# A change to a kernel

A Trainium2 kernel in Tile. Each change is traced through the code before it is run; then its result is given, and at the end why.

## The inputs

From the reference program:

~~~python
D_MODEL = 1024
BATCH = 1
SEQ = 256
DEPTH = 1
N_MIXERS = 2
N_META = 16
POOL_WINDOWS = (2, 4, 8, 16)
POOL_GROUPS = len(POOL_WINDOWS)
POOL_GROUP_DIM = D_MODEL // POOL_GROUPS
MAX_WIN = max(POOL_WINDOWS)
HEAD_DIM = 64
N_HEADS = D_MODEL // HEAD_DIM
ATTN_BLOCK = 128
NEG_INF = -1e30
N_EXPERTS = 32
TOP_K = 4
D_EXPERT = D_MODEL
SWIGLU_LIMIT = 7.0
SWIGLU_ALPHA = 1.702
EXPERT_ROW_BLOCK = 256
DEEPNORM_ALPHA = (2 * DEPTH) ** 0.25
DEEPNORM_BETA = (8 * DEPTH) ** -0.25
LN_EPS = 1e-5
N_POOL_LAYERS = (DEPTH + N_MIXERS - 1) // N_MIXERS
N_FOX_LAYERS = DEPTH // N_MIXERS
kernel_name = 'hybrid_pool_fox_moe_deepnorm'
_drawn_inputs = setup_inputs
def setup_inputs(seed: int = 0) -> dict:
    key = jax.random.key(seed)
    ks = jax.random.split(key, 15)
    d, e, f, h = D_MODEL, N_EXPERTS, D_EXPERT, N_HEADS
    nrm = jax.random.normal
    x = nrm(ks[0], (BATCH, SEQ, d), jnp.float32)
    meta_tokens = nrm(ks[1], (N_META, d), jnp.float32)
    pool_w = nrm(ks[2], (N_POOL_LAYERS, POOL_GROUPS, POOL_GROUP_DIM, POOL_GROUP_DIM), jnp.float32) * (POOL_GROUP_DIM ** -0.5 * DEEPNORM_BETA)
    pool_scale = 1.0 + 0.02 * nrm(ks[3], (N_POOL_LAYERS, d), jnp.float32)
    col_scale = jnp.concatenate([jnp.ones((2 * d,), jnp.float32),
                                 jnp.full((d,), DEEPNORM_BETA, jnp.float32),
                                 jnp.ones((h,), jnp.float32)])
    attn_w_in = nrm(ks[4], (N_FOX_LAYERS, d, 3 * d + h), jnp.float32) * (d ** -0.5) * col_scale
    attn_b_f = jax.random.uniform(ks[5], (N_FOX_LAYERS, h), jnp.float32, minval=1.0, maxval=4.0)
    attn_w_out = nrm(ks[6], (N_FOX_LAYERS, d, d), jnp.float32) * (d ** -0.5 * DEEPNORM_BETA)
    ln_g = 1.0 + 0.02 * nrm(ks[7], (DEPTH, 2, d), jnp.float32)
    ln_b = 0.01 * nrm(ks[8], (DEPTH, 2, d), jnp.float32)
    router_w = nrm(ks[9], (DEPTH, d, e), jnp.float32) * (d ** -0.5)
    router_b = 0.01 * nrm(ks[10], (DEPTH, e), jnp.float32)
    w1 = nrm(ks[11], (DEPTH, e, d, 2 * f), jnp.float32) * (d ** -0.5)
    b1 = 0.01 * nrm(ks[12], (DEPTH, e, 2 * f), jnp.float32)
    w2 = nrm(ks[13], (DEPTH, e, f, d), jnp.float32) * (f ** -0.5 * DEEPNORM_BETA)
    b2 = 0.01 * nrm(ks[14], (DEPTH, e, d), jnp.float32)
    return {'x': x, 'meta_tokens': meta_tokens, 'pool_w': pool_w, 'pool_scale': pool_scale,
            'attn_w_in': attn_w_in, 'attn_b_f': attn_b_f, 'attn_w_out': attn_w_out,
            'ln_g': ln_g, 'ln_b': ln_b, 'router_w': router_w, 'router_b': router_b,
            'w1': w1, 'b1': b1, 'w2': w2, 'b2': b2}
def setup_inputs(seed=0):
    import zlib
    import numpy as np
    out = dict(_drawn_inputs(seed))
    spreads = {}
    factors = {'meta_tokens': 2.838,
     'pool_scale': 3.574,
     'router_b': 3.761,
     'b1': 8.0,
     'b2': 8.0,
     'ln_b': 2.736}
    for name, (base, spread) in spreads.items():
        noise = np.random.default_rng([zlib.crc32(name.encode()), seed]).standard_normal(out[name].shape)
        drawn = base * np.exp(spread * noise) if base else spread * noise
        out[name] = __import__('jax').numpy.asarray(drawn.astype(out[name].dtype))
    for name, factor in factors.items():
        out[name] = (out[name] * factor).astype(out[name].dtype)
    return out
~~~

## The kernel

This version passes the check below.

~~~python
from contextlib import ExitStack
import concourse.bass as bass
import concourse.tile as tile
from concourse import mybir
from concourse.bass import ds
from concourse.masks import make_identity
from concourse._compat import with_exitstack
F32 = mybir.dt.float32
BF16 = mybir.dt.bfloat16
I32 = mybir.dt.int32
U32 = mybir.dt.uint32
AF = mybir.ActivationFunctionType
ALU = mybir.AluOpType
AX = mybir.AxisListType
P = 128
D = 1024
SEQ = 256
NT = SEQ // P
N_META = 16
WINDOWS = (2, 4, 8, 16)
G = len(WINDOWS)
GD = D // G
E = 32
K = 4
CAP = 64
KC = D // P
LIMIT = 7.0
SWIGLU_ALPHA = 1.702
DN_ALPHA = 2.0 ** 0.25
EPS = 1e-5
W_BUFS = 4
WARM = 4
REST = 8
LEN = N_META + SEQ
AUX = 5 * KC + E + KC * E
@with_exitstack
def moe_trunk(ctx: ExitStack, tc: tile.TileContext, x, pool_w, aux_in, b1_in, w1, w2, w2_last, b2, out):
    nc = tc.nc
    const = ctx.enter_context(tc.tile_pool(name="const", bufs=1))
    small = ctx.enter_context(tc.tile_pool(name="small", bufs=2))
    mid = ctx.enter_context(tc.tile_pool(name="mid", bufs=2))
    wpool = ctx.enter_context(tc.tile_pool(name="wpool", bufs=W_BUFS))
    psum = ctx.enter_context(tc.tile_pool(name="psum", bufs=1, space=bass.MemoryType.PSUM))
    def bank(tag, bufs):
        return psum.tile([P, 512], F32, tag=tag, name=f"ps_{tag}", bufs=bufs)
    def bank_h():
        return bank("h", 2)
    turns = [0, 0]
    def bank_t(i=None):
        if i is None:
            i = turns[0] = 1 - turns[0]
        return bank(f"t{i}", 1)
    def bank_y():
        return bank("y", 1)
    def bank_o(i=None):
        if i is None:
            i = turns[1] = (turns[1] + 1) % 3
        return bank(f"o{i}", 1)
    ident = const.tile([P, P], F32, name="ident")
    make_identity(nc, ident)
    slots = const.tile([P, CAP], F32, name="slots")
    eids = const.tile([P, E], F32, name="eids")
    ones_f = const.tile([P, P], F32, name="ones_f")
    nc.vector.memset(ones_f, 1.0)
    eps_in = const.tile([P, 1], F32, name="eps_in")
    nc.vector.memset(eps_in, EPS / DN_ALPHA ** 2)
    eps_out = const.tile([P, 1], F32, name="eps_out")
    nc.vector.memset(eps_out, EPS)
    root = const.tile([P, 1], F32, name="root")
    ones_b = const.tile([P, P], BF16, name="ones_b")
    nc.vector.memset(ones_b, 1.0)
    before = const.tile([P, P], BF16, name="before")
    h = const.tile([P, NT, D], F32, name="h")
    b2r = const.tile([E + 1, D], F32, name="b2r")
    aux = const.tile([P, AUX], F32, name="aux")
    b1 = const.tile([P, 2 * KC * E], F32, name="b1")
    psT, g0T, b0T, g1T, b1nT = (aux[:, i * KC:(i + 1) * KC] for i in range(5))
    rb = aux[:, 5 * KC:5 * KC + E]
    rw = aux[:, 5 * KC + E:].rearrange("p (k e) -> p k e", e=E)
    b1T = b1.rearrange("p (c e u) -> p c e u", c=KC, u=2)
    gates = const.tile([P, NT, E], F32, name="gates")
    place = const.tile([P, NT, E], F32, name="place")
    over = const.tile([1, 1], I32, name="over")
    def spread(row, i, p):
        for k in range(4):
            spread.last = nc.tensor.matmul(p[:, k * P:(k + 1) * P], rhs=ident, start=True, stop=True,
                                           lhsT=row[:, 4 * i + k:4 * i + k + 1].to_broadcast([P, P]))
        return p
    def columns():
        return [mid.tile([P, KC // 2, 2 * CAP], F32, tag=f"xg{i}", name=f"xg{i}") for i in range(2)]
    def stats(st, z, i):
        nc.vector.bn_stats(st[:, i, :], z[i])
    def moments(z, mv, st=None):
        if st is None:
            st = small.tile([P, 2, 6], F32, name="ln_st")
            for i in range(2):
                stats(st, z, i)
        nc.vector.bn_aggr(mv, st)
    def rstd(mv, eps):
        v = small.tile([P, NT], F32, name="ln_v")
        y = small.tile([P, NT], F32, name="ln_y")
        a = small.tile([P, NT], F32, name="ln_a")
        rstd.root = nc.scalar.activation(a, mv[:, :, 1], AF.Sqrt, bias=eps)
        nc.vector.tensor_scalar(v, mv[:, :, 1], eps, -0.5, op0=ALU.add, op1=ALU.mult)
        nc.vector.reciprocal(y, a)
        nc.vector.tensor_mul(a, y, y)
        nc.vector.tensor_mul(a, a, v)
        nc.vector.scalar_tensor_tensor(y, a, 1.5, y, op0=ALU.add, op1=ALU.mult)
        return y
    def halves(t):
        return [t[:, i:i + 512] for i in range(0, D, 512)]
    def dispatch(places, d):
        for t in range(NT):
            nc.vector.tensor_tensor(d[:, t], slots.unsqueeze(1).to_broadcast([P, 2, CAP]),
                                    places[:, t].unsqueeze(2).to_broadcast([P, 2, CAP]), op=ALU.is_equal)
    def gather(d, xg, banks):
        n = KC // len(banks)
        for b, bank_b in enumerate(banks):
            p = bank_b()
            for k in range(b * n, (b + 1) * n):
                for t in range(NT):
                    nc.tensor.matmul(p[:, (k % n) * P:(k % n + 1) * P], lhsT=h[:, t, k * P:(k + 1) * P],
                                     rhs=d[:, t].rearrange("p i s -> p (i s)"), start=(t == 0), stop=(t == NT - 1))
            for k in range(b * n, (b + 1) * n):
                pk = p[:, (k % n) * P:(k % n + 1) * P]
                if k < 4:
                    gx = nc.scalar.activation(xg[0][:, k, :], pk, AF.Identity, scale=g0T[:, k:k + 1],
                                              bias=b0T[:, k:k + 1])
                else:
                    nc.vector.tensor_scalar(xg[1][:, k - 4, :], pk, g0T[:, k:k + 1], b0T[:, k:k + 1],
                                            op0=ALU.mult, op1=ALU.add)
        return gx
    g1_b = const.tile([P, D], F32, name="g1_b")
    b1_b = const.tile([P, D], F32, name="b1_b")
    xg0 = columns()
    d0 = mid.tile([P, NT, 2, CAP], F32, tag="disp", name="d0")
    with tc.tile_pool(name="pro", bufs=1) as pro:
        xT = pro.tile([P, KC, LEN], F32, name="xT")
        zT = xT[:, :, N_META:]
        pw = pro.tile([P, G, 2, GD], F32, name="pw")
        xv = x.rearrange("p (k s) -> p k s", k=KC)
        pv = pool_w.rearrange("p (g c d) -> p g c d", g=G, c=2)
        nc.sync.dma_start(out=aux, in_=aux_in)
        for i in (1, 0):
            nc.sync.dma_start(out=xT[:, 4 * i:4 * i + 4], in_=xv[:, 4 * i:4 * i + 4])
            nc.sync.dma_start(out=pw[:, 2 * i:2 * i + 2], in_=pv[:, 2 * i:2 * i + 2])
        nc.sync.dma_start(out=b1, in_=b1_in)
        nc.scalar.dma_start(out=b2r, in_=b2)
        diff = pro.tile([P, P], F32, name="diff")
        nc.gpsimd.iota(diff, pattern=[[1, P]], base=0, channel_multiplier=-1, allow_small_or_imprecise_dtypes=True)
        nc.gpsimd.iota(slots, pattern=[[1, CAP]], base=0, channel_multiplier=0, allow_small_or_imprecise_dtypes=True)
        nc.gpsimd.iota(eids, pattern=[[1, E]], base=0, channel_multiplier=0, allow_small_or_imprecise_dtypes=True)
        nc.vector.tensor_scalar(before, diff, 0.0, None, op0=ALU.is_gt)
        def warm(n, p):
            for _ in range(n):
                w = nc.tensor.matmul(p, lhsT=ones_f, rhs=ones_f.unsqueeze(1).to_broadcast([P, 4, P]),
                                     start=True, stop=True)
            return w
        w = warm(WARM, bank_t())
        nc.scalar.activation(root, eps_in, AF.Sqrt)
        rg = pro.tile([P, KC, 2 * E], F32, name="rg")
        minus = pro.tile([P, P], F32, name="minus")
        nc.vector.memset(minus, -1.0)
        nc.vector.tensor_tensor(rg[:, :, :E], rw, g0T.unsqueeze(2).to_broadcast([P, KC, E]), op=ALU.mult)
        nc.vector.tensor_tensor(rg[:, :, E:], rw, b0T.unsqueeze(2).to_broadcast([P, KC, E]), op=ALU.mult)
        pc = bank_y()
        with tc.issue_after(w.ins):
            for k in range(KC):
                w = nc.tensor.matmul(pc[:, :2 * E], lhsT=minus, rhs=rg[:, k, :], start=(k == 0), stop=(k == KC - 1))
        with tc.issue_after(w.ins):
            warm(2, bank_t())
        cg = pro.tile([P, 2 * E], F32, name="cg")
        nc.scalar.copy(cg, pc[:, :2 * E])
        psc = pro.tile([P, KC], F32, name="psc")
        for g, wd in enumerate(WINDOWS):
            nc.scalar.mul(psc[:, 2 * g:2 * g + 2], psT[:, 2 * g:2 * g + 2], 1.0 / (wd * DN_ALPHA))
        uT = pro.tile([P, G, 2, SEQ], F32, name="uT")
        def pool(g):
            wd = WINDOWS[g]
            v = xT[:, 2 * g:2 * g + 2]
            n, s = 1, v
            while 2 * n < wd:
                s2 = pro.tile([P, 2, LEN], F32, tag=f"s{n % 3}", name="s2")
                nc.vector.tensor_tensor(s2[:, :, 2 * n - 1:], s[:, :, 2 * n - 1:], s[:, :, n - 1:LEN - n], op=ALU.add)
                s, n = s2, 2 * n
            o, lo = uT[:, g], N_META
            if wd == 2:
                nc.vector.tensor_tensor(o, v[:, :, lo - 1:LEN - 1], v[:, :, lo:], op=ALU.subtract)
            else:
                nc.vector.tensor_tensor(o, s[:, :, lo:], s[:, :, lo - n:LEN - n], op=ALU.add)
                nc.vector.scalar_tensor_tensor(o, v[:, :, lo:], -float(wd), o, op0=ALU.mult, op1=ALU.add)
        def mix(g, p):
            for c2 in range(2):
                for c in range(2):
                    nc.tensor.matmul(p[:, c2 * SEQ:(c2 + 1) * SEQ], lhsT=pw[:, g, c, c2 * P:(c2 + 1) * P],
                                     rhs=uT[:, g, c, :], start=(c == 0), stop=(c == 1))
        def sum_up(g, p):
            for c2 in range(2):
                k = 2 * g + c2
                nc.vector.scalar_tensor_tensor(zT[:, k], p[:, c2 * SEQ:(c2 + 1) * SEQ], psc[:, k:k + 1], zT[:, k],
                                               op0=ALU.mult, op1=ALU.add)
        pz = {g: b() for g, b in ((3, bank_h), (2, bank_h), (1, lambda: bank_o(2)), (0, bank_y))}
        for g in (3, 2, 1, 0):
            pool(g)
            mix(g, pz[g])
            if g == 1:
                sum_up(3, pz[3])
        for g in (2, 1, 0):
            sum_up(g, pz[g])
        nc.vector.tensor_sub(cg[:, E:], rb, cg[:, E:])
        zs = [[bank_t() for _ in range(NT)], [bank_o(t) for t in range(NT)]]
        mv = pro.tile([P, NT, 2], F32, name="mv")
        sts = [pro.tile([P, 2, 6], F32, name=f"st{t}") for t in range(NT)]
        def turn(i):
            for t in range(NT):
                for k in range(4):
                    nc.tensor.transpose(zs[i][t][:, k * P:(k + 1) * P], zT[:, 4 * i + k, t * P:(t + 1) * P], ident)
                nc.vector.bn_stats(sts[t][:, i, :], zs[i][t])
        turn(1)
        pls = [bank_h() for _ in range(NT)]
        for t in range(NT):
            for k in range(4, KC):
                nc.tensor.matmul(pls[t][:, :E], lhsT=zT[:, k, t * P:(t + 1) * P], rhs=rg[:, k, :E],
                                 start=(k == 4), stop=False)
        turn(0)
        for t in range(NT):
            for k in range(4):
                nc.tensor.matmul(pls[t][:, :E], lhsT=zT[:, k, t * P:(t + 1) * P], rhs=rg[:, k, :E],
                                 start=False, stop=(k == 3))
        for t in range(NT):
            nc.vector.bn_aggr(mv[:, t, :], sts[t])
        rs = rstd(mv, eps_in)
        nmr = pro.tile([P, NT], F32, name="nmr")
        nc.vector.scalar_tensor_tensor(nmr, mv[:, :, 0], -1.0, rs, op0=ALU.mult, op1=ALU.mult)
        logits = pro.tile([P, NT, E], F32, name="logits")
        top_v = pro.tile([P, NT, 8], F32, name="top_v")
        top_i = pro.tile([P, NT, 8], U32, name="top_i")
        top_f = pro.tile([P, NT, 8], F32, name="top_f")
        neg = pro.tile([P, NT], F32, name="neg")
        ex = pro.tile([P, NT, K], F32, name="ex")
        exs = pro.tile([P, NT], F32, name="exs")
        eq = pro.tile([P, NT, K, E], F32, name="eq")
        mask = pro.tile([P, NT, E], F32, name="mask")
        mask_b = pro.tile([P, NT, E], BF16, name="mask_b")
        for t in range(NT):
            nc.vector.scalar_tensor_tensor(logits[:, t, :], cg[:, :E], mv[:, t, 0:1], pls[t][:, :E],
                                           op0=ALU.mult, op1=ALU.add)
            nc.vector.scalar_tensor_tensor(logits[:, t, :], logits[:, t, :], rs[:, t:t + 1], cg[:, E:],
                                           op0=ALU.mult, op1=ALU.add)
        for i in range(2):
            for t in range(NT):
                nc.scalar.activation(h[:, t, i * 512:(i + 1) * 512], zs[i][t], AF.Identity,
                                     scale=rs[:, t:t + 1], bias=nmr[:, t:t + 1])
        def last_row(row, dst):
            for i in range(2):
                nc.scalar.copy(dst[:, i * 512:(i + 1) * 512], spread(row, i, bank_y()))
        last_row(g1T, g1_b)
        with tc.issue_after(spread.last.ins):
            warm(1, bank_o(2))
        for t in range(NT):
            nc.vector.max(top_v[:, t, :], logits[:, t, :])
            nc.vector.max_index(top_i[:, t, :], top_v[:, t, :], logits[:, t, :])
        nc.vector.tensor_copy(top_f, top_i)
        for t in range(NT):
            nc.vector.tensor_tensor(eq[:, t], eids.unsqueeze(1).to_broadcast([P, K, E]),
                                    top_f[:, t, :K].unsqueeze(2).to_broadcast([P, K, E]), op=ALU.is_equal)
            nc.vector.tensor_reduce(mask[:, t, :], eq[:, t].rearrange("p k e -> p e k"), axis=AX.X, op=ALU.add)
        nc.vector.tensor_copy(mask_b, mask)
        pp = bank_o(2)
        nc.tensor.matmul(pp[:, 0:E], lhsT=before, rhs=mask_b[:, 0, :], start=True, stop=True)
        nc.tensor.matmul(pp[:, E:2 * E], lhsT=before, rhs=mask_b[:, 1, :], start=True, stop=False)
        nc.tensor.matmul(pp[:, E:2 * E], lhsT=ones_b, rhs=mask_b[:, 0, :], start=False, stop=True)
        nc.tensor.matmul(pp[0:1, 2 * E:3 * E], lhsT=ones_b[:, 0:1], rhs=mask_b[:, 0, :], start=True, stop=False)
        nc.tensor.matmul(pp[0:1, 2 * E:3 * E], lhsT=ones_b[:, 0:1], rhs=mask_b[:, 1, :], start=False, stop=True)
        nc.vector.scalar_tensor_tensor(place, pp[:, :2 * E].rearrange("p (t e) -> p t e", t=NT), 1.0, mask,
                                       op0=ALU.add, op1=ALU.mult)
        nc.vector.tensor_scalar_add(place, place, -1.0)
        dispatch(place[:, :, 0:2], d0)
        gx = gather(d0, xg0, (bank_t, bank_t, bank_o, bank_o))
        nc.vector.tensor_scalar_mul(neg, top_v[:, :, 0], -1.0)
        with tc.issue_after(gx.ins):
            for t in range(NT):
                nc.scalar.activation(ex[:, t, :], top_v[:, t, :K], AF.Exp, bias=neg[:, t:t + 1],
                                     accum_out=exs[:, t:t + 1])
        nc.vector.reciprocal(exs, exs)
        for t in range(NT):
            nc.vector.tensor_scalar_mul(ex[:, t, :], ex[:, t, :], exs[:, t:t + 1])
            nc.vector.tensor_mul(eq[:, t], eq[:, t], ex[:, t, :].unsqueeze(2).to_broadcast([P, K, E]))
            nc.vector.tensor_reduce(gates[:, t, :], eq[:, t].rearrange("p k e -> p e k"), axis=AX.X, op=ALU.add)
        most = small.tile([1, 1], F32, name="most")
        nc.vector.tensor_reduce(most, pp[0:1, 2 * E:3 * E], axis=AX.X, op=ALU.max)
        nc.vector.tensor_copy(over, most)
    work = ctx.enter_context(tc.tile_pool(name="work", bufs=1))
    acc = work.tile([P, NT, D], F32, name="acc")
    def load_w1(src, pieces=((0, 4), (0, 4))):
        v = src.rearrange("(i p j) f -> i p j f", p=P, j=4)
        ts = []
        for i, js in enumerate(pieces):
            wt = wpool.tile([P, 4, 2 * D], F32, tag="w", name="w1t")
            for j, j2 in zip(js, js[1:]):
                nc.sync.dma_start(out=wt[:, j:j2], in_=v[i][:, j:j2])
            ts.append(wt)
        return lambda k: ts[k // 4][:, k % 4, :]
    def load_w2(src, js=(0, KC)):
        v = src.rearrange("(p j) f -> p j f", j=KC)
        wt = wpool.tile([P, KC, D], F32, tag="w", name="w2t")
        for j, j2 in zip(js, js[1:]):
            nc.sync.dma_start(out=wt[:, j:j2], in_=v[:, j:j2])
        return lambda k: wt[:, k, :].rearrange("p (c o s) -> p o c s", c=2, o=2)
    def load_w2_halves():
        ts = wpool.tile([P, 2, KC, 512], F32, tag="w", name="w2h")
        for c, pieces in enumerate(((0, 4, 8), (0, 4, 6, 8))):
            for k, k2 in zip(pieces, pieces[1:]):
                nc.sync.dma_start(out=ts[:, c, k:k2], in_=w2_last[c, :, k:k2])
        return [ts[:, c] for c in range(2)]
    def dispatched(places):
        d = mid.tile([P, NT, 2, CAP], F32, tag="disp", name="disp")
        dispatch(places, d)
        return d
    def slot_rows(d, gate):
        dg = work.tile([P, NT, 2, CAP], F32, tag="dg", name="dg", bufs=1)
        nc.vector.tensor_mul(dg, d, gate.unsqueeze(3).to_broadcast([P, NT, 2, CAP]))
        s = work.tile([P, 2, SEQ], F32, tag="srow", name="srow", bufs=2)
        p = bank_t()
        for t in range(NT):
            nc.tensor.transpose(p[:, t * P:(t + 1) * P], dg[:, t].rearrange("p i s -> p (i s)"), ident)
        nc.scalar.copy(s[:, 0], p[:, :SEQ])
        nc.scalar.copy(s[:CAP, 1], p[CAP:, :SEQ])
        nc.scalar.copy(s[CAP:, 1], p[:CAP, :SEQ])
        return s
    def mlp_in(xcols, w1k):
        ph = [bank_h() for _ in range(2)]
        for k in range(KC):
            wk = w1k(k)
            for u in range(2):
                for hf in range(2):
                    last[k // 4] = nc.tensor.matmul(ph[u][hf * CAP:(hf + 1) * CAP], lhsT=xcols(k),
                                                    rhs=wk[:, u * D + hf * 512:u * D + (hf + 1) * 512],
                                                    start=(k == 0), stop=(k == KC - 1))
        return ph
    def swiglu(ph, bias, banks=(bank_t, bank_t)):
        pre = []
        for u in range(2):
            hs = work.tile([P, 512], F32, tag="hs", name="hs", bufs=3)
            nc.scalar.copy(hs, ph[u])
            pt = banks[u]()
            for j in range(4):
                nc.tensor.transpose(pt[:, j * P:(j + 1) * P], hs[:, j * P:(j + 1) * P], ident)
            a = work.tile([P, KC, CAP], F32, tag=f"a{u}", name=f"a{u}", bufs=1)
            nc.vector.tensor_add(a, pt.rearrange("p (c s) -> p c s", s=CAP),
                                 bias[:, :, u].unsqueeze(2).to_broadcast([P, KC, CAP]))
            pre.append(a)
        gate, up = pre
        nc.vector.tensor_scalar_min(gate, gate, LIMIT)
        sig = work.tile([P, KC, CAP], F32, tag="sig", name="sig", bufs=1)
        nc.scalar.activation(sig, gate, AF.Sigmoid, scale=SWIGLU_ALPHA)
        nc.vector.tensor_scalar(up, up, LIMIT, -LIMIT, op0=ALU.min, op1=ALU.max)
        nc.vector.tensor_mul(gate, gate, sig)
        act = work.tile([P, KC, CAP], F32, tag="act", name="act", bufs=2)
        nc.vector.scalar_tensor_tensor(act.rearrange("p c s -> p (c s)"), up.rearrange("p c s -> p (c s)"), 1.0,
                                       gate.rearrange("p c s -> p (c s)"), op0=ALU.add, op1=ALU.mult)
        return act
    def rows_of(o, i):
        r = (o ^ i) * CAP
        return slice(r, r + CAP)
    def out_evac(py, y, cols, i):
        for o in range(2):
            r = rows_of(o, i)
            if o:
                nc.scalar.copy(y[r, o, cols], py[o])
            else:
                nc.vector.tensor_copy(y[r, o, cols], py[o])
    def mlp_out(act, w2k, y, i, to=bank_y):
        p = to()
        py = [p[rows_of(o, i)] for o in range(2)]
        for n in range(KC):
            hf, j = divmod(n, 4)
            wk = w2k(n)
            for o in range(2):
                nc.tensor.matmul(py[o], lhsT=act[:, 2 * j + hf, :], rhs=wk[:, o],
                                 start=(n == 0), stop=(n == KC - 1))
        out_evac(py, y, slice(0, 512), i)
    def mlp_out_half(py, act, wt, ks):
        for n in ks:
            hf, j = divmod(n, 4)
            for o in range(2):
                nc.tensor.matmul(py[o], lhsT=act[:, 2 * j + hf, :], rhs=wt[:, n, o * 256:(o + 1) * 256],
                                 start=(n == 0), stop=(n == KC - 1))
    def outputs():
        return work.tile([P, 2, 512], F32, tag="y", name="y", bufs=2)
    def combine(y, s, first=False):
        for t in range(NT):
            for o in range(2):
                p = bank_o()
                nc.tensor.matmul(p, lhsT=s[:, o, t * P:(t + 1) * P], rhs=y[:, o, :], start=True, stop=True)
                a = acc[:, t, :].rearrange("p (c o s) -> p o c s", c=2, o=2)[:, o]
                pv = p.rearrange("p (c s) -> p c s", c=2)
                if first:
                    nc.vector.tensor_copy(a, pv)
                else:
                    nc.vector.tensor_add(a, a, pv)
    def add_rest():
        for i in range(2):
            sl = slice(i * 512, (i + 1) * 512)
            p = spread(g0T, i, bank_o())
            for t in range(NT):
                r = work.tile([P, 512], F32, tag="hs", name="rest", bufs=3)
                nc.vector.tensor_mul(r, h[:, t, sl], p)
                nc.vector.scalar_tensor_tensor(acc[:, t, sl], r, DN_ALPHA, acc[:, t, sl], op0=ALU.mult, op1=ALU.add)
        p = bank_o()
        for t in range(NT):
            nc.tensor.transpose(p[:E, t * P:(t + 1) * P], gates[:, t, :], ident)
        gT = work.tile([E + 1, SEQ], F32, name="gT")
        nc.vector.memset(gT[E:E + 1, :], DN_ALPHA)
        nc.scalar.copy(gT[:E], p[:E, :SEQ])
        for t in range(NT):
            for i in range(2):
                p = bank_o()
                sl = slice(i * 512, (i + 1) * 512)
                nc.tensor.matmul(p, lhsT=gT[:, t * P:(t + 1) * P], rhs=b2r[:, sl], start=True, stop=True)
                nc.vector.tensor_add(acc[:, t, sl], acc[:, t, sl], p)
    def store(z, g, b, sts=(None, None)):
        mv, os = small.tile([P, NT, 2], F32, name="ln_mv"), []
        for t in range(NT):
            moments(z[t], mv[:, t, :], sts[t])
            os.append([o.rearrange("p k s -> p (k s)") for o in columns()])
        rs = rstd(mv, eps_out)
        for t in range(NT):
            for i in range(2):
                nc.vector.scalar_tensor_tensor(os[t][i], z[t][i], mv[:, t, 0:1], halves(g)[i],
                                               op0=ALU.subtract, op1=ALU.mult)
        for t in range(NT):
            for i in range(2):
                nc.vector.scalar_tensor_tensor(os[t][i], os[t][i], rs[:, t:t + 1], halves(b)[i],
                                               op0=ALU.mult, op1=ALU.add)
                nc.sync.dma_start(out=out[t * P:(t + 1) * P, i * 512:(i + 1) * 512], in_=os[t][i])
    def overflow():
        with tc.For_i(0, E, 1) as e:
            pe = work.tile([P, NT, 2], F32, tag="pe", name="pe", bufs=2)
            ge = work.tile([P, NT, 2], F32, tag="ge", name="ge", bufs=2)
            be = work.tile([P, KC, 1, 2], F32, tag="be", name="be", bufs=2)
            nc.vector.tensor_copy(pe[:, :, 0:1], place[:, :, ds(e, 1)])
            nc.vector.tensor_scalar_add(pe[:, :, 1:2], place[:, :, ds(e, 1)], -float(CAP))
            for i in range(2):
                nc.vector.tensor_copy(ge[:, :, i:i + 1], gates[:, :, ds(e, 1)])
            nc.vector.tensor_copy(be, b1T[:, :, ds(e, 1), :])
            w1k = load_w1(w1[ds(e, 1)].rearrange("e d f -> (e d) f"))
            w2k = load_w2(w2[ds(e, 1)].rearrange("e d f -> (e d) f"))
            for c in range(1, SEQ // CAP, 2):
                nc.vector.tensor_scalar_add(pe, pe, -float(CAP if c == 1 else 2 * CAP))
                d = dispatched(pe)
                xg = columns()
                gather(d, xg, (bank_o, bank_o))
                s = slot_rows(d, ge)
                y = outputs()
                for i in range(2):
                    ph = mlp_in(lambda k: xg[k // 4][:, k % 4, i * CAP:(i + 1) * CAP], w1k)
                    mlp_out(swiglu(ph, be[:, :, 0, :]), w2k, y, i)
                combine(y, s)
    pairs, acts, w2s, last = {}, {}, {}, [None, None]
    def prepare(pair):
        d = dispatched(place[:, :, 2 * pair:2 * pair + 2])
        s = slot_rows(d, gates[:, :, 2 * pair:2 * pair + 2])
        xg = columns()
        gather(d, xg, (bank_o, bank_o))
        pairs[pair] = s, outputs(), xg
    def finish(e, to=bank_y):
        pair, i = divmod(e, 2)
        mlp_out(acts[e], w2s[e], pairs[pair][1], i, to)
    pairs[0] = None, None, xg0
    z = []
    def onto(y, s, c, last=False):
        for t in range(NT):
            for o in range(2):
                nc.tensor.matmul(z[t][c][:, o * 256:(o + 1) * 256], lhsT=s[:, o, t * P:(t + 1) * P],
                                 rhs=y[:, o, c * 256:(c + 1) * 256], start=False, stop=last and o == 1,
                                 skip_group_check=True)
    for e in range(E):
        pair, i = divmod(e, 2)
        js = (0, 4) if e < E - 5 else (0, 2, 4)
        w1k = load_w1(w1[e], (js, js if e < E - 1 else (0, 2, 3, 4)))
        for x in range(max(e - 1, 0), e + (e == E - 3)):
            if e <= E - 3:
                w2s[x] = load_w2(w2[x], [2 * j for j in js])
        if i == 0:
            xg = pairs[pair][-1]
        ph = mlp_in(lambda k: xg[k // 4][:, k % 4, i * CAP:(i + 1) * CAP], w1k)
        if e == 0:
            with tc.issue_after(last[1].ins):
                pairs[0] = slot_rows(d0, gates[:, :, 0:2]), outputs(), xg0
        elif e <= E - 3:
            if i and pair:
                s, y, _ = pairs[pair - 1]
                with tc.issue_after(last[0].ins):
                    combine(y, s, pair == 1)
            finish(e - 1)
        acts[e] = swiglu(ph, b1T[:, :, e, :], (bank_t, bank_t) if e < E - 2 else (lambda: bank_t(0), bank_y))
        if e == E - 1:
            nc.scalar.activation(root, acts[e][:, 0, 0:1], AF.Sqrt, scale=0.0, bias=eps_out)
        if i and e + 1 < E:
            prepare(pair + 1)
        if e == REST:
            with tc.issue_after(last[1].ins):
                add_rest()
        if e == REST + 4:
            with tc.issue_after(last[1].ins):
                last_row(b1nT, b1_b)
        if e == E - 3:
            finish(e, lambda: bank_t(0))
            s, y, _ = pairs[pair]
            z += [[bank_o(), bank_o()], [bank_o(), bank_t(1)]]
            for t in range(NT):
                for c in range(2):
                    nc.tensor.matmul(z[t][c], lhsT=ident, rhs=acc[:, t, c * 512:(c + 1) * 512], start=True, stop=False,
                                     skip_group_check=True)
            for c in range(2):
                onto(y, s, c)
    s, y, _ = pairs[E // 2 - 1]
    mlp_out(acts[E - 2], load_w2(w2[E - 2], (0, 2, 4, 6, 8)), y, 0, bank_h)
    wts = load_w2_halves()
    sts = [small.tile([P, 2, 6], F32, name="ln_st") for _ in range(NT)]
    pys = []
    for c in range(2):
        p = (bank_h, bank_y)[c]()
        pys.append([p[rows_of(o, 1), :256] for o in range(2)])
    def close(c):
        out_evac(pys[c], y, slice(c * 256, (c + 1) * 256), 1)
        onto(y, s, c, True)
        for t in range(NT):
            stats(sts[t], z[t], c)
    mlp_out_half(pys[0], acts[E - 1], wts[0], range(KC))
    mlp_out_half(pys[1], acts[E - 1], wts[1], range(4))
    close(0)
    mlp_out_half(pys[1], acts[E - 1], wts[1], range(4, KC))
    close(1)
    store(z, g1_b, b1_b, sts)
    with tc.issue_after(rstd.root.ins):
        for t in range(NT):
            for c in range(2):
                nc.scalar.copy(acc[:, t, c * 512:(c + 1) * 512], z[t][c])
    n_over = nc.values_load(over[0:1, 0:1], min_val=0, max_val=SEQ)
    with tc.If(n_over > CAP):
        overflow()
        store([halves(acc[:, t, :]) for t in range(NT)], g1_b, b1_b)
def kernel(**inputs):
    import numpy as np
    import concourse.bacc as bacc
    from concourse.bass_utils import run_bass_kernel_spmd
    f = {n: np.asarray(a) for n, a in inputs.items()}
    pw = f["pool_w"].reshape(G, 2, P, GD).transpose(2, 0, 1, 3).reshape(P, -1)
    b1t = f["b1"].reshape(E, 2, 2, 4, P).transpose(4, 3, 2, 0, 1).reshape(P, -1)
    aux = [f["pool_scale"].reshape(KC, P).T, f["ln_g"].reshape(2, KC, P)[0].T, f["ln_b"].reshape(2, KC, P)[0].T,
           f["ln_g"].reshape(2, KC, P)[1].T, f["ln_b"].reshape(2, KC, P)[1].T,
           np.broadcast_to(f["router_b"].reshape(1, E), (P, E)),
           f["router_w"].reshape(KC, P, E).transpose(1, 0, 2).reshape(P, -1)]
    x = np.concatenate([f["meta_tokens"], f["x"].reshape(SEQ, D)])
    laid = {
        "x": x.T.reshape(KC, P, LEN).transpose(1, 0, 2).reshape(P, -1),
        "pool_w": pw,
        "aux": np.concatenate(aux, axis=1),
        "b1": b1t,
        "w1": f["w1"].reshape(E, KC // 4, 4, P, 2 * D).transpose(0, 1, 3, 2, 4).reshape(E, D, 2 * D),
        "w2": f["w2"].reshape(E, KC, P, D).transpose(0, 2, 1, 3).reshape(E, D, D),
        "w2_last": f["w2"].reshape(E, KC, P, 2, 512)[-1].transpose(2, 1, 0, 3),
        "b2": np.concatenate([f["b2"].reshape(E, D), f["ln_b"].reshape(2, D)[:1]]),
    }
    nc = bacc.Bacc("TRN2", target_bir_lowering=False, num_devices=1)
    arrays, args = {}, []
    for name, a in laid.items():
        a = np.ascontiguousarray(a)
        arrays[f"in_{name}"] = a
        args.append(nc.dram_tensor(f"in_{name}", a.shape, mybir.dt.from_np(a.dtype), kind="ExternalInput").ap())
    args.append(nc.dram_tensor("out", (SEQ, D), F32, kind="ExternalOutput").ap())
    with tile.TileContext(nc) as tc:
        moe_trunk(tc, *args)
    r = run_bass_kernel_spmd(nc, [arrays], core_ids=[0])
    return r.results[0]["out"].reshape(1, SEQ, D)
~~~

## The check

Each version is built for the chip and then run in the instruction-level simulator with its race detector on. The run must end, and the outputs must be finite and agree with the reference within bounds. A version can fail by a data race, a semaphore race, a deadlock, NaN or inf, wrong values, a read of memory that it has not written, or a refusal by the build. The simulator fills memory that was never written with NaN and refuses most reads of bytes that still belong to an earlier tile. Tile gives a tile its slot at its first write; tiles of one tag take their slots in the order in which the code first writes them, while other ready work may be reordered; a deadlock over slots is found when the kernel is built. The race detector takes semaphore waits and drains, with what follows from them, as order. Queue order serves between TensorE's matmuls and transposes, except in the row-tile case below; on another engine it does not order a compute instruction's write after an earlier compute instruction's read, whatever the distance. It also counts as data races, when nothing orders them, two engines on one PSUM bank and 32-partition quadrant, reads included; two matmuls from different row tiles of one tiling mode into one bank and quadrant; and two Pool instructions in which different Q7 cores both read or both write the same 16 partitions, the cores being counted from each operand's start partition. A wait on an engine's compute instruction covers its earlier compute instructions. Most reads of SBUF or PSUM bytes last written under another tensor's name are refused, padding included.

## Change 1, to the kernel above

~~~diff
--- before.py
+++ after.py
@@ -88,14 +88,6 @@
         return p
     def columns():
         return [mid.tile([P, KC // 2, 2 * CAP], F32, tag=f"xg{i}", name=f"xg{i}") for i in range(2)]
-    def stats(st, z, i):
-        nc.vector.bn_stats(st[:, i, :], z[i])
-    def moments(z, mv, st=None):
-        if st is None:
-            st = small.tile([P, 2, 6], F32, name="ln_st")
-            for i in range(2):
-                stats(st, z, i)
-        nc.vector.bn_aggr(mv, st)
     def rstd(mv, eps):
         v = small.tile([P, NT], F32, name="ln_v")
         y = small.tile([P, NT], F32, name="ln_y")
@@ -107,8 +99,6 @@
         nc.vector.tensor_mul(a, a, v)
         nc.vector.scalar_tensor_tensor(y, a, 1.5, y, op0=ALU.add, op1=ALU.mult)
         return y
-    def halves(t):
-        return [t[:, i:i + 512] for i in range(0, D, 512)]
     def dispatch(places, d):
         for t in range(NT):
             nc.vector.tensor_tensor(d[:, t], slots.unsqueeze(1).to_broadcast([P, 2, CAP]),
@@ -419,21 +409,23 @@
                 sl = slice(i * 512, (i + 1) * 512)
                 nc.tensor.matmul(p, lhsT=gT[:, t * P:(t + 1) * P], rhs=b2r[:, sl], start=True, stop=True)
                 nc.vector.tensor_add(acc[:, t, sl], acc[:, t, sl], p)
-    def store(z, g, b, sts=(None, None)):
+    def store(z, sts):
         mv, os = small.tile([P, NT, 2], F32, name="ln_mv"), []
         for t in range(NT):
-            moments(z[t], mv[:, t, :], sts[t])
+            nc.vector.bn_aggr(mv[:, t, :], sts[t])
             os.append([o.rearrange("p k s -> p (k s)") for o in columns()])
         rs = rstd(mv, eps_out)
-        for t in range(NT):
-            for i in range(2):
-                nc.vector.scalar_tensor_tensor(os[t][i], z[t][i], mv[:, t, 0:1], halves(g)[i],
+        def apart(v):
+            return v.rearrange("p (c s) -> p c s", c=2)
+        for t in range(NT):
+            for o in range(2):
+                nc.vector.scalar_tensor_tensor(apart(os[t][o]), z[t][o], mv[:, t, 0:1], by_tile(g1_b)[:, o],
                                                op0=ALU.subtract, op1=ALU.mult)
         for t in range(NT):
-            for i in range(2):
-                nc.vector.scalar_tensor_tensor(os[t][i], os[t][i], rs[:, t:t + 1], halves(b)[i],
+            for o in range(2):
+                nc.vector.scalar_tensor_tensor(apart(os[t][o]), apart(os[t][o]), rs[:, t:t + 1], by_tile(b1_b)[:, o],
                                                op0=ALU.mult, op1=ALU.add)
-                nc.sync.dma_start(out=out[t * P:(t + 1) * P, i * 512:(i + 1) * 512], in_=os[t][i])
+                nc.sync.dma_start(out=out[t * P:(t + 1) * P, o * 512:(o + 1) * 512], in_=os[t][o])
     def overflow():
         with tc.For_i(0, E, 1) as e:
             pe = work.tile([P, NT, 2], F32, tag="pe", name="pe", bufs=2)
@@ -469,19 +461,20 @@
         mlp_out(acts[e], w2s[e], pairs[pair][1], i, to)
     pairs[0] = None, None, xg0
     z = []
-    def onto(y, s, c, last=False):
-        for t in range(NT):
-            for o in range(2):
-                nc.tensor.matmul(z[t][c][:, o * 256:(o + 1) * 256], lhsT=s[:, o, t * P:(t + 1) * P],
-                                 rhs=y[:, o, c * 256:(c + 1) * 256], start=False, stop=last and o == 1,
-                                 skip_group_check=True)
+    def by_tile(v):
+        return v.rearrange("p (c o s) -> p o c s", c=2, o=2)
+    def onto(y, s, cols, i=None, last=False):
+        for t in range(NT):
+            for o in range(2):
+                r = slice(0, P) if i is None else rows_of(o, i)
+                nc.tensor.matmul(z[t][o][:, cols], lhsT=s[r, o, t * P:(t + 1) * P], rhs=y[r, o, cols],
+                                 start=False, stop=last, skip_group_check=True)
     for e in range(E):
         pair, i = divmod(e, 2)
-        js = (0, 4) if e < E - 5 else (0, 2, 4)
-        w1k = load_w1(w1[e], (js, js if e < E - 1 else (0, 2, 3, 4)))
+        w1k = load_w1(w1[e], ((0, 4), (0, 4) if e < E - 1 else (0, 2, 3, 4)))
         for x in range(max(e - 1, 0), e + (e == E - 3)):
             if e <= E - 3:
-                w2s[x] = load_w2(w2[x], [2 * j for j in js])
+                w2s[x] = load_w2(w2[x])
         if i == 0:
             xg = pairs[pair][-1]
         ph = mlp_in(lambda k: xg[k // 4][:, k % 4, i * CAP:(i + 1) * CAP], w1k)
@@ -510,38 +503,43 @@
             s, y, _ = pairs[pair]
             z += [[bank_o(), bank_o()], [bank_o(), bank_t(1)]]
             for t in range(NT):
-                for c in range(2):
-                    nc.tensor.matmul(z[t][c], lhsT=ident, rhs=acc[:, t, c * 512:(c + 1) * 512], start=True, stop=False,
+                for o in range(2):
+                    nc.tensor.matmul(z[t][o], lhsT=ident, rhs=by_tile(acc[:, t])[:, o], start=True, stop=False,
                                      skip_group_check=True)
-            for c in range(2):
-                onto(y, s, c)
+            onto(y, s, slice(0, 512))
     s, y, _ = pairs[E // 2 - 1]
     mlp_out(acts[E - 2], load_w2(w2[E - 2], (0, 2, 4, 6, 8)), y, 0, bank_h)
     wts = load_w2_halves()
-    sts = [small.tile([P, 2, 6], F32, name="ln_st") for _ in range(NT)]
+    sts = [small.tile([P, 4, 6], F32, name="ln_st") for _ in range(NT)]
     pys = []
     for c in range(2):
         p = (bank_h, bank_y)[c]()
         pys.append([p[rows_of(o, 1), :256] for o in range(2)])
     def close(c):
-        out_evac(pys[c], y, slice(c * 256, (c + 1) * 256), 1)
-        onto(y, s, c, True)
-        for t in range(NT):
-            stats(sts[t], z[t], c)
+        cols = slice(c * 256, (c + 1) * 256)
+        out_evac(pys[c], y, cols, 1)
+        onto(y, s, cols, 1, c == 1)
+        for t in range(NT):
+            for o in range(2):
+                nc.vector.bn_stats(sts[t][:, 2 * c + o, :], z[t][o][:, cols])
     mlp_out_half(pys[0], acts[E - 1], wts[0], range(KC))
-    mlp_out_half(pys[1], acts[E - 1], wts[1], range(4))
+    onto(y, s, slice(0, 512), 0)
     close(0)
-    mlp_out_half(pys[1], acts[E - 1], wts[1], range(4, KC))
+    mlp_out_half(pys[1], acts[E - 1], wts[1], range(KC))
     close(1)
-    store(z, g1_b, b1_b, sts)
+    store([[z[t][o].rearrange("p (c s) -> p c s", c=2) for o in range(2)] for t in range(NT)], sts)
     with tc.issue_after(rstd.root.ins):
         for t in range(NT):
-            for c in range(2):
-                nc.scalar.copy(acc[:, t, c * 512:(c + 1) * 512], z[t][c])
+            for o in range(2):
+                nc.scalar.copy(by_tile(acc[:, t])[:, o], z[t][o].rearrange("p (c s) -> p c s", c=2))
     n_over = nc.values_load(over[0:1, 0:1], min_val=0, max_val=SEQ)
     with tc.If(n_over > CAP):
         overflow()
-        store([halves(acc[:, t, :]) for t in range(NT)], g1_b, b1_b)
+        sts = [small.tile([P, 2, 6], F32, name="ln_st2") for _ in range(NT)]
+        for t in range(NT):
+            for i in range(2):
+                nc.vector.bn_stats(sts[t][:, i, :], acc[:, t, i * 512:(i + 1) * 512])
+        store([[by_tile(acc[:, t])[:, o] for o in range(2)] for t in range(NT)], sts)
 def kernel(**inputs):
     import numpy as np
     import concourse.bacc as bacc
@@ -574,4 +572,4 @@
     with tile.TileContext(nc) as tc:
         moe_trunk(tc, *args)
     r = run_bass_kernel_spmd(nc, [arrays], core_ids=[0])
-    return r.results[0]["out"].reshape(1, SEQ, D)
+    return r.results[0]["out"].reshape(SEQ, 2, 2, 256).transpose(0, 2, 1, 3).reshape(1, SEQ, D)
~~~

### Trace

1. Hunks in order.
- `stats`, `moments` and `halves` are removed.
- `store(z, sts)` reads `z[t][o]` as [P,2,256], reads `by_tile(g1_b)` and `by_tile(b1_b)`, and writes `os` (tags xg0, xg1) and `out` columns o*512.
- `by_tile` is new. `onto` takes `cols` and `i`, and slices `s` and `y` by `rows_of(o, i)`.
- `load_w1` and `load_w2` use fewer DMA pieces (tag w).
- The seed of `z[t][o]` reads `by_tile(acc[:, t])[:, o]`. At e = 29 one `onto(y, s, slice(0, 512))` follows.
- `ln_st` grows to [P,4,6]. `close` calls `onto` with i = 1 and issues four `bn_stats`. A new `onto(..., 0)` precedes `close(0)`.
- The copy back to `acc` goes through `by_tile`. The overflow branch gets `ln_st2`.
- The host transposes the output.

2. Layout. `by_tile` maps feature c*512 + o*256 + s to [o, c, s]. `load_w2` gives `wk[:, o]` the same way, so column c*256+s of `y[:, o]` holds that feature. The seed puts `acc` feature (c, o, s) into `z[t][o]` column c*256+s. The two agree. `load_w2_halves` gives `wts[c][:, n, o*256:]`, feature (c, o, s), evacuated to `y[r, o, c*256:]`. That agrees too. `out` column o*512 + c*256 + s is read by the host as `reshape(SEQ, 2, 2, 256)` = [o, c, s], and `transpose(0, 2, 1, 3)` restores [c, o, s]. The indices close.

3. Loads. With `js = (0, KC)` one DMA covers rows 0:8 of `w2t`. `(0, 4)` covers each `w1t`, and `(0, 2, 3, 4)` covers the second at e = 31. Every byte is loaded, and the order of tiles on tag w is unchanged.

4. Are rows of `y` written before `onto` reads them? `rows_of(o, i)` is `(o ^ i) * CAP`.
- At e = 29, `finish(28)` and `finish(29)` have filled all 128 rows of pair 14's `y`.
- For pair 15, `mlp_out(acts[30], ..., y, 0, bank_h)` writes `y[0:64, 0]` and `y[64:128, 1]`, columns 0:512. `onto(y, s, slice(0, 512), 0)` reads exactly those.
- `close(c)` writes `y[64:128, 0, cols]` and `y[0:64, 1, cols]`, and `onto(y, s, cols, 1)` reads exactly those.
- `s[:, 0]` has expert 30 in rows 0:64, and `s[CAP:, 1]` is `p[:CAP]`, expert 30 again. Rows of `s` and `y` match.
No unwritten byte is read.

5. Accumulation bits. Each seed has `start=True` over 128 partitions and 512 columns of its own bank. The Trainium skill, PSUM page, states that such a matmul clears the bank's bits and sets those it writes. All later `onto` matmuls have `start=False` and add. Each column receives pair 14, expert 30 and expert 31 once. `stop=last` is set only in `close(1)`, and that page gives `last_mm` no effect on hardware. `bn_stats` in `close(0)` reads columns 0:256 inside the group, which the page allows when synchronised.

6. Statistics. `sts[t][:, 2*c+o]` fills entries 0, 1 in `close(0)` and 2, 3 in `close(1)`, each over 256 columns. All four are written before `bn_aggr`. Two tiles share tag `ln_st` in `small` with `bufs=2`, and `moments` no longer allocates there. `ln_st2` has two tiles and two slots, both written before `store`. The growth is a few hundred bytes.

7. Operand legality. `lhsT=s[64:128, ...]` and `rhs=y[64:128, ...]` both start at partition 64, a legal tile row. In `store`, `z[t][o]` is the only PSUM tensor input. The SBUF operands `by_tile(g1_b)[:, o]` and `mv` start at partition 0, and the patterns are [P,2,256]. The seed's `rhs` streams 512 elements into one bank. The builder's shape checks are not printed. `mlp_out` already pairs `wk[:, o]` [P,2,256] with a flat [64,512] output, the same form.

8. Row tiles. Before the change every `onto` matmul contracted over 128 rows. Now the i-variants contract over 64 rows with 128 output partitions. Banks by call:
- `onto(..., 0)`: `z[t][0]` from rows 0:64, `z[t][1]` from rows 64:128, columns 0:512.
- `close(0)`: `z[t][0]` from rows 64:128, `z[t][1]` from rows 0:64, columns 0:256.
- `close(1)`: the same rows as `close(0)`, columns 256:512.
Within one call the two row tiles go to different banks. Across calls each of the four banks is written from row tile 0 and from row tile 64, in one tiling mode, on all four quadrants. The check counts that as a race unless a wait orders the pair, since queue order does not serve across row tiles. The Trainium skill, PSUM page, says different row tiles must be kept off one bank by software. Tile gives two TensorE instructions queue order only, so the write-after-write on `z` adds no semaphore between them.

9. Does a chain through another engine order the pair? Call the first group A (`onto(..., 0)`) and the second B (`onto` in `close(0)`). The written TensorE order is `mlp_out_half(pys[0], ...)`, A, B.
- B on `z[0][0]` reads `y[64:128, 0, 0:256]`, written by `nc.vector.tensor_copy(y[r, o, cols], py[o])`.
- B on `z[0][1]` reads `y[0:64, 1, 0:256]`, written by `nc.scalar.copy`.
- Those copies wait on the matmuls that write `pys[0]`. These stand before A, so the wait covers them and earlier matmuls, not A.
- The copies write `y` rows that A does not read (64:128 of o = 0, 0:64 of o = 1), so their bytes give no write-after-read wait on A.
- No other engine reads `z` between A and B. The first `bn_stats` on `z` follows B, and it orders only `close(1)`'s matmuls after it.
In the written order nothing orders A and B.

10. Can scheduling close it? A needs only expert 30's `y`, while `mlp_out_half(pys[0])` needs the later DMAs of `w2h`. If Tile issues all four A matmuls ahead of the last `pys[0]` matmul, the copies' wait covers A and B becomes ordered through them. The `w2h` slot is the fourth of tag w beside e = 31's two `w1t` tiles and expert 30's `w2t`, so its DMAs can be issued early. They still queue behind 4 MiB of `w2[30]`. Its first piece is 1 MiB (`ts[:, 0, 0:4]`, 128 × 4 × 512 × 4 bytes), the second another 1 MiB. A becomes ready after the `y` evacuation of expert 30, and `acts[31]` is ready earlier. Whether A slips in ahead depends on modelled DMA timing. A coarser tracking of `y` by whole tile would also order the copies after A. No printed line states either, and no `tc.issue_after` places A. The order therefore rests on no line of the code.

11. Removed code. The split of `mlp_out_half(pys[1], ...)` carried no wait of its own. Banks of `pys[0]` (h) and `pys[1]` (y) are allocated as before, and slot order is unchanged. The copy back to `acc` and the overflow `store` use matching [P,2,256] views.

12. Weighing. Values, coverage of reads, slots and operand rules close in steps 2 to 7 and 11. The open fault is in steps 8 to 10: matmuls from row tile 0 and row tile 64 write the same `z[t][o]` bank with only queue order between them in the written sequence. A reordering of A ahead of the `pys[0]` group could hide it, so it is likely rather than certain. A builder refusal over 64-row matmuls in the group is less likely. The forecast is a data race on the `z` banks between `onto(y, s, slice(0, 512), 0)` and the `onto` in `close(0)`.

Verdict before the run: it fails with a data race (chance of passing: 30 in 100).

### Result

The version failed with a data race.

~~~text
PsumBankConflict: PSUM bank conflict (core 0): PE WRITE(ps_t1_3719) and the earlier PE WRITE(ps_t1_3719) both use PSUM bank 0, partitions 0-31, and nothing orders them: the earlier instruction is PE instruction #2251 and engine PE is only synchronized with PE instructions through #2250. PSUM collision: two Tensor Engine matmuls from different row tiles (stationary operands at SBUF partitions 64 and 0, tiling mode 64x128) write the same PSUM bank quadrant (partitions 0-127 and 0-127) without ordering. The PE array runs different row tiles of one tiling mode concurrently; on trn2 this is NRT error 1004 (PSUM_COLLISION) at 4 or more fp32 columns per matmul and silently wrong sums at 1-2 columns.
Prior Instruction I-3910 :  PE Matmult out=[dt.float32@ps_t1_3719_set:[[512, 128], [1, 512]]] in=[dt.float32@y_3696_set+66048:[[1024, 64], [1, 512]], dt.float32@srow_3661_set+33152:[[512, 64], [1, 128]]] start_tensor_calc=False stop_tensor_calc=False tile_size=(64, 128) tile_position=(64, 0)  update:S[PE_49]++1
Current Instruction I-3916 :  PE Matmult out=[dt.float32@ps_t1_3719_set:[[512, 128], [1, 256]]] in=[dt.float32@y_3696_set+512:[[1024, 64], [1, 256]], dt.float32@srow_3661_set+384:[[512, 64], [1, 128]]] start_tensor_calc=False stop_tensor_calc=False tile_size=(64, 128) tile_position=(0, 0)  update:S[PE_49]++1
~~~

## Trying a fix

Steps 8 and 9 found it. I-3910, #2251, is `onto(..., 0)` on `z[1][1]` from rows 64:128; I-3916 is `close(0)`'s from rows 0:64, both on `ps_t1_3719`. PE is synchronized through #2250. A repair must place every early matmul before the `pys[0]` ones that the copies await.

~~~diff
--- before.py
+++ after.py
@@ -465,9 +465,11 @@
         return v.rearrange("p (c o s) -> p o c s", c=2, o=2)
     def onto(y, s, cols, i=None, last=False):
+        done = []
         for t in range(NT):
             for o in range(2):
                 r = slice(0, P) if i is None else rows_of(o, i)
-                nc.tensor.matmul(z[t][o][:, cols], lhsT=s[r, o, t * P:(t + 1) * P], rhs=y[r, o, cols],
-                                 start=False, stop=last, skip_group_check=True)
+                done.append(nc.tensor.matmul(z[t][o][:, cols], lhsT=s[r, o, t * P:(t + 1) * P], rhs=y[r, o, cols],
+                                             start=False, stop=last, skip_group_check=True))
+        return done
     for e in range(E):
         pair, i = divmod(e, 2)
@@ -523,6 +525,8 @@
             for o in range(2):
                 nc.vector.bn_stats(sts[t][:, 2 * c + o, :], z[t][o][:, cols])
-    mlp_out_half(pys[0], acts[E - 1], wts[0], range(KC))
-    onto(y, s, slice(0, 512), 0)
+    mlp_out_half(pys[0], acts[E - 1], wts[0], range(4))
+    for n, m in zip(range(4, KC), onto(y, s, slice(0, 512), 0)):
+        with tc.issue_after(m.ins):
+            mlp_out_half(pys[0], acts[E - 1], wts[0], (n,))
     close(0)
     mlp_out_half(pys[1], acts[E - 1], wts[1], range(KC))
~~~

Each early matmul precedes one of n = 4 to 7, and accumulation keeps n = 7 last. Both copies in `close(0)` wait for an n = 7 matmul, which covers all four, and `close(0)`'s `onto` waits for the copies. `close(1)` uses the same row tile per bank as `close(0)`. The edges follow written order, so no cycle arises. What remains is a fault the race hid, in values or in `store`. Chance of passing: 86 in 100.

The patched version passed the check.

The pass bears out the cure: every matmul of `onto(y, s, slice(0, 512), 0)` is issued before an n = 7 matmul of `pys[0]` that a copy awaits; no chip ran it. It gives up Tile's freedom to issue each of n = 4 to 7 ahead of the early matmul that it is tied to. "A repair must place every early matmul" is too strong: keeping each `z` bank on one row tile would also do. No other printed place needs mending.

## Why change 1 failed

The rule that decides the case stands in the message and in the Trainium skill, PSUM — Partial Sum Buffer, which agree: different row tiles of one tiling mode may not write one bank and quadrant unordered. Before the change, `onto` contracted over all 128 rows, so it used one row tile.

That page reports error 1004 at 4 or more fp32 columns, so a chip is harmed when the two matmuls overlap (not run).

The trace in hindsight. Step 8 decided it, by listing which row tile writes each `z` bank per call; step 9 argued that, in the written order, the `y` copies give no wait on group A. Step 10 rested on a guess about DMA timing, including "`acts[31]` is ready earlier". The result settles its doubt: neither reordering nor tracking of `y` by whole tile ordered the last A matmul.

If the A matmuls kept their order among themselves, the reported synchronization leaves only that matmul uncovered at the reported B matmul, which is narrower than the four banks of step 8. What covered the other three, a partial reordering ahead of the last `pys[0]` matmul or a wait that step 9 did not count, is not printed. The patched version fixes that order for all four.

Step 7 rested on unprinted builder checks and on `mlp_out` doing the same; the build accepted those operands. The trace named no second fault, and the passing run showed none.

To carry over. When a change narrows matmuls from 128 to 64 contraction rows, list for each PSUM bank the start partition of every matmul's operands. Where two row tiles of one tiling mode write the same quadrant of a bank, here from partition 0 and from partition 64, the later write needs a semaphore chain covering the last earlier matmul of the other row tile, or an explicit drain of TensorE between the two. A layout that gives each row tile its own bank also does. Where the chain runs through a copy, fix the queue order of the matmuls that the copy's wait is to cover.
